# Two-layer encoder step: spatial gating, window pooling, FFNs, adaptive RMS norms

A Trainium2 kernel in Tile, and a series of changes to it. Each change is traced through the code, then its result is given.

The token columns are cut into three tiles of 384, 384 and 288, and `passes` lists which FFN chunk runs over which tiles. One list, `stream`, loads `x` blocks, weights and `ada` items in order through three `raw` slots (the `ada` items before `first_ada` through `W` slots); `do_w` splits each weight into a high and a low F32R tile in the 16-slot tag `W`, and `stream_ready` lets the stream run eight weight items ahead of `wdone`. TensorE forms three products per term into the tags `pu` and `pd` (2 + 3 banks) and uses `pm` (3 banks) for transposes and norm sums, while ScalarE and VectorE apply activations, split hidden tiles and add into `acc`. Each item writes its four `up` steps and leaves its `down` in `pending`, which `flush()` writes after the next item's first `up`, or before it where `run_ffn` flushes at a first chunk; norms, pooling and output run as generator fillers that `weave` and `finish` pull. Tile orders the engines from the data and from the slots of each tag.

## The inputs

The reference program's inputs, by name, type and shape:

~~~text
x_prompt: float32 [1, 1024, 1024]
x_sample: float32 [1, 32, 1024]
cache_pool: float32 [1, 1, 15, 1024]
c_prompt: float32 [1, 1024]
c_sample: float32 [1, 1024]
g_norm: float32 [2, 4, 1024]
w_ada: float32 [2, 1024, 6144]
b_ada: float32 [2, 6144]
sgu_w_in: float32 [1, 1024, 4096]
sgu_g_v: float32 [1, 2048]
sgu_w_s: float32 [1, 8, 128, 128]
sgu_b_s: float32 [1, 8, 128]
sgu_w_out: float32 [1, 2048, 1024]
pool_w_grp: float32 [1, 4, 256, 256]
pool_scale: float32 [1, 1024]
ffn_w_up: float32 [2, 1024, 4096]
ffn_w_down: float32 [2, 4096, 1024]
~~~

## The kernel

This version passes the check below. Parts that the changes do not touch are left out, as marked.

~~~python
from collections import deque
from contextlib import ExitStack
import concourse.bass as bass
import concourse.tile as tile
from concourse import mybir
from concourse.masks import make_identity
from concourse._compat import with_exitstack
F32 = mybir.dt.float32
F32R = mybir.dt.float32r
AF = mybir.ActivationFunctionType
ALU = mybir.AluOpType
AX = mybir.AxisListType
P = 128
D = 1024
KB = D // P
SEQ = 1024
DEC = 32
SGU = 2048
FF = 4096
EPS = 1e-6
HALO = 16
NV = 2
TILES = [(0, 384, 0), (384, 384, 0), (768, 256, DEC)]
NT = len(TILES)
W_SLOTS = 16
RAW_SLOTS = 3
WINDOWS = (2, 4, 8, 16)
# ... lines 28 to 53 left out
):
# ... lines 55 to 58 left out
    def tick(us):
        time["pe"] += us
        time["dve"] = max(time["dve"], time["pe"] - 4.0)
    def on_dve(op, fixed, rate):
        def run(out, *args, **kw):
            n = 1
            for k in out.shape[1:]:
                n *= k
            time["dve"] += fixed + n / rate
            return op(out, *args, **kw)
        return run
# ... lines 70 to 72 left out
    def pool(name, **kw):
        return ctx.enter_context(tc.tile_pool(name=name, bufs=1, reuse_waits="tile", **kw))
    const = pool("const")
    work = pool("work")
    psum = pool("psum", space=bass.MemoryType.PSUM)
    dram = pool("dram", space=bass.MemoryType.DRAM)
# ... lines 79 to 84 left out
    acc = [const.tile([P, KB, HALO + n], F32, name=f"acc{t}") for t, n in enumerate(ncol)]
    xd = [dram.tile([P, KB, n], F32, name=f"xd{t}") for t, n in enumerate(ncol)]
    vd = dram.tile([SEQ + DEC, SGU], F32, name="vd")
    LAST = [(0, 0, P), (P, 0, P), (ncol[-1] - P, P - DEC, DEC)]
    xtd = dram.tile([P, len(LAST), D], F32, name="xtd")
    ident = const.tile([P, P], F32, name="ident")
    make_identity(nc, ident)
    onesr = const.tile([P, P], F32R, name="ones")
    one = work.tile([P, 384], F32, tag="c", bufs=3, name="one")
# ... lines 94 to 96 left out
    pick = const.tile([P, 64], F32, name="pick")
    nc.vector.memset(pick, 0.0)
    nc.vector.memset(pick[:, 31:32], 1.0)
    inv = const.tile([P, 16], F32, name="inv")
    epsT = const.tile([P, 1], F32, name="eps")
    nc.vector.memset(epsT, EPS * D / P)
    eps1 = const.tile([P, 1], F32, name="eps1")
# ... lines 104 to 106 left out
    def A(t, kb, c0=0, w=None):
        w = ncol[t] - c0 if w is None else w
        return acc[t][:, kb, HALO + c0 : HALO + c0 + w]
    def room(part, t, name, dtype=F32):
        return work.tile([P, KB, ncol[t]], dtype, tag=f"h{part}{t}", bufs=1, name=name)
    def ps_up(name):
        return psum.tile([P, 512], F32, tag="pu", bufs=2, name=name)
    def ps_dn(name):
        return psum.tile([P, 512], F32, tag="pd", bufs=3, name=name)
    def ps_ms(name):
        return psum.tile([P, 512], F32, tag="pm", bufs=3, name=name)
    def t_m(name):
        return work.tile([P, 384], F32, tag="m", bufs=3, name=name)
    def t_c(name):
        return work.tile([P, 384], F32, tag="c", bufs=3, name=name)
    def t_st(name):
        return work.tile([P, 4], F32, tag="st", bufs=6, name=name)
    def t_x(name, shape):
        return work.tile(shape, F32, tag="x3", bufs=3, name=name)
    def t_raw(name):
        return work.tile([P, 1024], F32, tag="raw", bufs=RAW_SLOTS, name=name)
# ... lines 128 to 138 left out
    for i, parts in enumerate(rows):
        n = sum(k for _, k in parts)
        raw = t_m(f"row{i}")
        at = 0
        for ap, k in parts:
            nc.scalar.dma_start(raw[at : at + k, :P], ap)
            at += k
        if i == 2:
            act(out=raw[0:16, P : 2 * P], in_=raw[0:16, :P], func=AF.Silu)
        pt = ps_ms(f"rowT{i}")
        nc.tensor.transpose(pt[:, :n], raw[:n, :P], ident[:n, :n])
        if i == 2:
            nc.tensor.transpose(pt[:, 64:80], raw[0:16, P : 2 * P], ident[0:16, 0:16])
        v = const.tile([P, n], F32, name=f"vec{i}")
        nc.vector.tensor_copy(v, pt[:, :n])
        vecs.append(v)
        if i == 2:
            csil = const.tile([P, KB, NV], F32, name="csil")
            nc.vector.tensor_copy(csil, pt[:, 64:80].rearrange("p (v k) -> p k v", v=NV))
            csil32 = work.tile([P, NV, 256], F32, tag="aa", bufs=1, name="csil32").rearrange(
# ... lines 159 to 161 left out
            nc.vector.tensor_copy(csil32[:, :, 0:NV], csil)
    gT = vecs[0]
    bT = vecs[1]
    pscale = vecs[2][:, 16:24]
    gvT = vecs[2][:, 24:40]
    def g_of(l, f):
        return gT[:, (l * 4 + f) * 8 : (l * 4 + f) * 8 + 8]
    ssx = const.tile([P, 9], F32, name="ssx")
    nc.vector.memset(ssx, 1.0)
    mod = const.tile([P, 2, 48, NV], F32, name="mod")
    coef = const.tile([P, 2, 4, NV, 8], F32, name="coef")
    stream = []
    witem = {}
    def add_w(key, ap, shape):
        stream.append(("w", key, ap, shape))
    def add_ada(l, j):
        sl, q = j // 2, j % 2
        stream.append(
            (
                "ada",
                (l, sl, q),
                w_ada[l][q * 512 : (q + 1) * 512, sl * 256 : (sl + 1) * 256].rearrange(
                    "(k p) f -> p k f", p=P
                ),
                (4, 256),
            )
        )
    def add_x(b):
        if b < 8:
            ap = x_prompt[0, b * P : (b + 1) * P, :]
        else:
            ap = x_sample[0]
        stream.append(("x", b, ap, None))
    def v_item(p, q):
        return (
            ("v", p, q),
            sgu_w_in[0][q * 256 : (q + 1) * 256, SGU + p * 512 : SGU + (p + 1) * 512].rearrange(
                "(k p) f -> p k f", p=P
            ),
            (2, 512),
        )
    def w_vpiece(p):
        for q in range(4):
            add_w(*v_item(p, q))
    def w_groups(gs):
        for g in gs:
            for k in range(2):
                f = 2 * g + k
                add_w(
                    ("u", g, k),
                    sgu_w_in[0][:, f * P : (f + 1) * P].rearrange("(k p) f -> p k f", p=P),
                    (8, P),
                )
        for q in range(2):
            for g in gs:
                add_w(
                    ("o", g, q),
                    sgu_w_out[0][g * 256 : (g + 1) * 256, q * 512 : (q + 1) * 512].rearrange(
                        "(k p) d -> p k d", p=P
                    ),
                    (2, 512),
                )
    def w_chunk(n):
        l, c, _ = passes[n]
        for j in range(4):
            f = 4 * c + j
            add_w(
                ("up", n, j),
                ffn_w_up[l][:, f * P : (f + 1) * P].rearrange("(k p) f -> p k f", p=P),
                (8, P),
            )
        for q in range(4):
            add_w(
                ("dn", n, q),
                ffn_w_down[l][c * 512 : (c + 1) * 512, q * 256 : (q + 1) * 256].rearrange(
                    "(j p) d -> p j d", p=P
                ),
                (4, 256),
            )
    every = list(range(NT))
    passes = [(0, c, [t]) for t in every for c in (0, 1)]
    passes += [(0, c, every) for c in range(2, 4)]
    passes += [(0, c, [t]) for t in every for c in range(4, 8)]
    passes += [(1, c, [t]) for t in every for c in range(4)]
    passes += [(1, c, every) for c in range(4, 8)]
    rest = []
    def some_ada(n):
        for _ in range(min(n, len(rest))):
            add_ada(*rest.pop(0))
    for b in range(3):
        add_x(b)
    for q in range(4):
        if q == 3:
            for b in range(3, 6):
                add_x(b)
        for j in (8 + 2 * q, 9 + 2 * q, 2 * q, 2 * q + 1):
            add_ada(0, j)
        for p in range(2):
            add_w(*v_item(p, q))
    first_ada = len(stream)
    for b in range(6, 9):
        add_x(b)
    rest += [(0, j) for j in range(16, 48)]
    some_ada(10)
    for p in range(2, 4):
        w_vpiece(p)
        some_ada(8)
    rest += [(1, j) for j in (*range(8, 16), *range(8), *range(16, 48))]
    groups = [(g, g + 1) for g in range(0, 8, 2)]
    for i, gs in enumerate(groups):
        w_groups(gs)
        if i < 3:
            some_ada((6, 8, 8)[i])
    wide = [n for n, (l, _, tiles) in enumerate(passes) if len(tiles) > 1]
    for n in range(len(passes)):
        w_chunk(n)
        if n in wide:
            some_ada(12 if passes[n][0] == 0 else 2)
    some_ada(99)
    worder = [s[1] for s in stream if s[0] == "w"]
    wpos = {k: i for i, k in enumerate(worder)}
    wdone = set()
    raws = {}
    loads = {}
    state = {"issued": 0, "next": 0, "raw": 0}
    deferred = []
    def in_raw(k):
        return not (stream[k][0] == "ada" and k < first_ada)
    def issue():
        while state["issued"] < len(stream):
            k = state["issued"]
            kind, key, ap, shape = stream[k]
            if in_raw(k):
                if state["raw"] == RAW_SLOTS:
                    return
                state["raw"] += 1
                r = t_raw(f"raw{k}")
            else:
                r = work.tile([P, 1024], F32, tag="W", bufs=W_SLOTS, name=f"raw{k}")
            if kind == "x":
                nr = P if key < 8 else DEC
                i = nc.sync.dma_start(r[:nr, :], ap)
            else:
                i = nc.sync.dma_start(r.rearrange("p (a b) -> p a b", a=shape[0]), ap)
            raws[k] = r
            loads[key] = i.ins
            state["issued"] += 1
    def do_w(key, r):
        wh = work.tile([P, 1024], F32R, tag="W", bufs=W_SLOTS, name="wh_" + "_".join(map(str, key)))
        wl = work.tile([P, 1024], F32R, tag="W", bufs=W_SLOTS, name="wl_" + "_".join(map(str, key)))
        act(out=wh, in_=r, func=AF.Copy)
        tt(out=wl, in0=r, in1=wh.bitcast(F32), op=ALU.subtract)
        witem[key] = (wh, wl)
    ada_acc = {}
    def ada_finish(l, sl, view):
        nk = 2 * view.shape[1]
        m = mod[:, l, 2 * sl : 2 * sl + nk, :].rearrange("p (s h) v -> p s h v", h=2)
        b = bT[:, l * 48 + 2 * sl : l * 48 + 2 * sl + nk].rearrange("p (s h) -> p s h", h=2)
        tt(out=m, in0=view, in1=b.unsqueeze(3).broadcast_to([P, nk // 2, 2, NV]), op=ALU.add)
        which, k0 = sl // 4, 2 * (sl % 4)
        slot = {1: (0, 0), 2: (1, 1), 4: (2, 2), 5: (3, 3)}.get(which)
        if slot is not None:
            cf, gi = slot
            for v in range(NV):
                stt(
                    out=coef[:, l, cf, v, k0 : k0 + nk],
                    in0=mod[:, l, 2 * sl : 2 * sl + nk, v],
                    scalar=1.0 if cf in (0, 2) else 0.0,
                    in1=g_of(l, gi)[:, k0 : k0 + nk],
                    op0=ALU.add,
                    op1=ALU.mult,
                )
    def do_ada_pe(l, sl, q, r):
        if q == 0:
            ada_acc[0] = ps_ms(f"ada{l}_{sl}")
        pa = ada_acc[0]
        for c in range(4):
            mm(
                pa[32 * c : 32 * c + 32, :256],
                csil32[:, 4 * q + c, :],
                r[:, c * 256 : (c + 1) * 256],
                start=q == 0,
                stop=q == 1,
                tile_position=(0, 32 * c),
                skip_group_check=True,
            )
        if q == 0:
            return
        s = t_m(f"adas{l}_{sl}")
        act(out=s[:, :256], in_=pa[:, :256], func=AF.Copy)
        def fold():
            pb = ps_ms(f"adat{l}_{sl}")
            for h in range(2):
                nc.tensor.transpose(pb[:, h * P : (h + 1) * P], s[:, h * P : (h + 1) * P], ident)
            red = t_st(f"adar{l}_{sl}")
            nc.vector.tensor_reduce(
                out=red.rearrange("p (h m) -> p h m", h=2),
                in_=pb[:, :256].rearrange("p (h c m) -> p h m c", h=2, c=4)[:, :, 0:NV, :],
                op=ALU.add,
                axis=AX.X,
            )
            ada_finish(l, sl, red.rearrange("p (s h m) -> p s h m", s=1, h=2))
        deferred.append(fold)
    def do_ada(l, sl, q, r):
        if q == 0:
            ada_acc[0] = work.tile([P, NV, 256], F32, tag="aa", bufs=1, name=f"aa{l}_{sl}")
# ... lines 368 to 398 left out
            def fold2():
                pb = ps_ms(f"adat{l}_{sl}")
                nc.tensor.transpose(pb[:, :P], s[:, :P], ident)
                ada_finish(
                    l,
                    sl - 3,
                    pb[:, :P].rearrange("p (v h m) -> p m h v", v=NV, h=2)[:, 0:4],
                )
            deferred.append(fold2)
        deferred.append(fold)
    def run_deferred():
        for _ in range(len(deferred)):
            deferred.pop(0)()
# ... lines 412 to 433 left out
    def stream_ready():
        k = state["next"]
        if k >= len(stream):
            return False
        if stream[k][0] == "w":
            i = wpos[stream[k][1]] - W_SLOTS // 2
            return i < 0 or worder[i] in wdone
        return True
    def stream_step():
        k = state["next"]
        kind, key, ap, shape = stream[k]
        issue()
        run_deferred()
        r = raws.pop(k)
        if kind == "w":
            do_w(key, r)
        elif kind == "ada":
            (do_ada_pe if k < first_ada else do_ada)(*key, r)
        else:
            do_x(key, r)
        state["next"] += 1
        if in_raw(k):
            state["raw"] -= 1
        issue()
    def need_w(key):
        while key not in witem:
            assert stream_ready(), key
            stream_step()
        return witem[key]
    def need_ada(l, which):
        k = max(i for i, s in enumerate(stream) if s[0] == "ada" and s[1] == (l, which * 4 + 3, 1))
        while state["next"] <= k:
            assert stream_ready()
            stream_step()
        run_deferred()
        run_deferred()
    def w_finish(key):
        wdone.add(key)
    fillers = deque()
    sticky = []
    gates = {}
    def pull(force=False):
        def open_(f):
            return force or gates.get(f[0], 0.0) <= time["pe"]
# ... lines 478 to 482 left out
        else:
            f = next((f for f in list(fillers)[:2] if open_(f)), None)
            if f is None:
                return False
        try:
            step = next(f[1])
        except StopIteration:
            fillers.remove(f)
            return True
        if step is True:
# ... lines 493 to 496 left out
    def weave(streams=1):
        if streams:
            n = 0
            run_deferred()
            while n < streams and stream_ready():
                stream_step()
                n += 1
        while time["dve"] < time["pe"] and fillers:
            if not pull():
                break
    def finish(tag):
        while any(f[0] == tag for f in fillers):
            pull(True)
    def spread(t, ss, tag, out, dg):
# ... lines 511 to 528 left out
    class Stat:
        def __init__(self, t, tag, split=True):
            self.t, self.tag, self.n, self.split = t, tag, ncol[t], split
        def square(self, k, src=None):
# ... lines 533 to 551 left out
            if k + w == KB and self.split:
                self.parts = [
                    work.tile([P, 384], F32R, tag=g, bufs=3, name=f"s{g}_{self.tag}") for g in "cm"
# ... lines 555 to 565 left out
        def finish(self, out):
            n = self.n
            yield 1.2
            pn = ps_ms(f"pn_{self.tag}")
            for i, x in enumerate(self.parts):
                mm(pn[:, :n], onesr, x[:, :n], start=i == 0, stop=i == 1)
            tick(0.4)
            q = t_m(f"q_{self.tag}")[:, :n]
            r = work.tile([P, 384], F32, tag="rr", bufs=2, name=f"r_{self.tag}")[:, :n]
            act(out=r, in_=pn[:, :n], func=AF.Abs_reciprocal_sqrt, scale=1.0 / D)
            act(out=q, in_=r, func=AF.Square)
            yield 2.5
            stt(out=q, in0=pn[:, :n], scalar=-0.5 / D, in1=q, op0=ALU.mult, op1=ALU.mult)
            stt(out=r, in0=q, scalar=1.5, in1=r, op0=ALU.add, op1=ALU.mult)
            out.append(r)
            yield False
# ... lines 582 to 585 left out
        def load(k2):
            xos[k2] = t_x(f"xo_{tag}_{k2}", [P, 2, n])
            nc.sync.dma_start(xos[k2], xd[t][:, 2 * k2 : 2 * k2 + 2, :])
# ... lines 589 to 616 left out
    def modulate(st, l, cf, sh, keep=False):
        t = st.t
        got = []
        yield from st.finish(got)
        yield from apply(t, l, cf, sh, got[0])
# ... lines 622 to 647 left out
    def first_norm(t):
        n = ncol[t]
        nb = 3
        cp = t_c(f"r_h0_{t}")
        got = []
        yield from spread(t, ssx[:, 3 * t : 3 * t + nb], f"h0_{t}", got, cp)
        act(out=cp[:, :n], in_=got[0][:, :n], func=AF.Copy)
        yield "statistics"
        yield from apply(t, 0, 0, 0, cp, keep=True)
    def products(ps, n, terms):
        last = len(terms) - 1
        tick(3 * len(terms) * (0.004 + n / 2265.0))
        for i, (wh, wl, rh, rl) in enumerate(terms):
            mm(ps[:, :n], wh, rh, start=i == 0, stop=False)
            mm(ps[:, :n], wh, rl, start=False, stop=False)
            mm(ps[:, :n], wl, rh, start=False, stop=i == last)
    ssqv = const.tile([P, 9, 4], F32, name="ssqv")
# ... lines 665 to 687 left out
    def v_end(ps, p, b):
        m = P if b < 8 else DEC
        vt = t_x(f"vt{p}_{b}", [P, 512])
        z = ps
        if b == 8:
            act(out=vt[:m, :], in_=ps[m : 2 * m, :], func=AF.Copy)
            tt(out=vt[:m, :], in0=vt[:m, :], in1=ps[:m, :], op=ALU.add)
            z = vt
        act(out=vt[:m, :], in_=z[:m, :], func=AF.Gelu_apprx_tanh)
        act(out=ps[:m, :], in_=vt[:m, :], func=AF.Square, accum_out=ssqv[:m, b, p : p + 1])
        nc.sync.dma_start(vd[b * P : b * P + m, p * 512 : (p + 1) * 512], vt[:m, :])
    def statistics(h):
        while next(h) != "statistics":
            pass
    def stream_to(kind, key):
        k = max(i for i, s in enumerate(stream) if s[0] == kind and s[1] == key)
        while state["next"] <= k:
            stream_step()
        run_deferred()
# ... lines 707 to 712 left out
    for q in range(4):
        stream_to("w", ("v", 0, q))
        next(h0)
        stream_to("w", ("v", 1, q))
        next(h0)
        if q < 2:
            stream_to("ada", (0, q + 1, 1))
        elif q == 2:
            stream_to("x", 5)
            statistics(h1)
            stream_to("ada", (0, 3, 1))
        else:
            stream_to("x", 8)
            statistics(h2)
        for ps, (p, b) in zip(early_ps, early):
            v_mm(ps, p, b, (2 * q, 2 * q + 1))
    for h in (h0, h1):
        for _ in h:
            pass
    for ps, (p, b) in zip(early_ps, early):
        v_end(ps, p, b)
    for _ in h2:
        pass
    hs = []
    for half in range(2):
        x = work.tile([P, 384], F32R, tag="rr", bufs=2, name=f"hs{half}")[:, : 8 * DEC].rearrange(
            "p (k n) -> p k n", k=4
        )
        ks = slice(4 * half, 4 * half + 4)
        nc.vector.tensor_copy(x[:, :, 0:DEC], hh[NT - 1][:, ks, 256 : 256 + DEC])
        nc.vector.tensor_copy(x[:, :, DEC:], hl[NT - 1][:, ks, 256 : 256 + DEC])
        hs.append(x)
    rv = const.tile([P, 9], F32, name="rv")
    rms = const.tile([P, 9, 2], F32, name="rms")
    def v_rms(t):
        c = slice(3 * t, 3 * t + 3)
        x, m, q = rv[:, c], rms[:, c, 0], rms[:, c, 1]
        nc.vector.tensor_reduce(out=x, in_=ssqv[:, c, :], op=ALU.add, axis=AX.X)
        ts(m, x, 1.0 / SGU, EPS, op0=ALU.mult, op1=ALU.add)
        act(out=x, in_=m, func=AF.Sqrt)
        nc.vector.reciprocal(out=x, in_=x)
        tt(out=q, in0=x, in1=x, op=ALU.mult)
        stt(out=q, in0=q, scalar=-0.5, in1=m, op0=ALU.mult, op1=ALU.mult)
        stt(out=x, in0=q, scalar=1.5, in1=x, op0=ALU.add, op1=ALU.mult)
    v_order = [(1, 2)]
    v_order += [(p, b) for p in range(2) for b in range(3, 9)]
    v_order += [(p, b) for p in range(2, 4) for b in range(9)]
    for p, b in v_order:
        ps = ps_dn(f"pv{p}_{b}")
        v_mm(ps, p, b, range(KB))
        v_end(ps, p, b)
        if p == 2 and b < NT:
            with tc.issue_after(loads[("v", 2, 3)]):
                nc.sync.dma_start(xd[b], acc[b][:, :, HALO:])
        if p == 3 and b % 3 == 2:
            v_rms(b // 3)
        weave()
    def sgu_state():
        for q in range(4):
            vs = t_x(f"vst{q}", [P, 512])
            nc.sync.dma_start(vs[:DEC, :], vd[SEQ : SEQ + DEC, q * 512 : (q + 1) * 512])
            gb = t_x(f"gvb{q}", [P, 512])
            nc.sync.dma_start(
                gb[:DEC, :], sgu_g_v[0, q * 512 : (q + 1) * 512].partition_broadcast(DEC)
            )
            stt(
                out=vs[:DEC, :],
                in0=vs[:DEC, :],
                scalar=rv[:DEC, 8:9],
                in1=gb[:DEC, :],
                op0=ALU.mult,
                op1=ALU.mult,
            )
            nc.sync.dma_start(state_sgu_sample[0, 0, :, q * 512 : (q + 1) * 512], vs[:DEC, :])
            yield False
    fillers.append(("state", sgu_state()))
    pending = []
    def flush():
        while pending:
            pending.pop(0)()
    def t_hid(kind, name):
        return work.tile([P, 384], F32R, tag="h" + kind, bufs=5, name=name)
    def split(dst_hi, dst_lo, src, n):
        act(out=dst_hi[:, :n], in_=src[:, :n], func=AF.Copy)
        tt(out=dst_lo[:, :n], in0=src[:, :n], in1=dst_hi[:, :n].bitcast(F32), op=ALU.subtract)
    def accumulate(t, d, ps, first):
        n = ncol[t]
        if first:
            act(out=A(t, d), in_=ps[:, :n], func=AF.Copy)
        else:
            tt(out=A(t, d), in0=A(t, d), in1=ps[:, :n], op=ALU.add)
    def up_terms(wkey, t):
        wh, wl = need_w(wkey)
        return [
            (wh[:, k * P : (k + 1) * P], wl[:, k * P : (k + 1) * P], hh[t][:, k, :], hl[t][:, k, :])
            for k in range(KB)
        ]
    sgu_stack = ExitStack()
    sgu = sgu_stack.enter_context(tc.tile_pool(name="sgu", bufs=1, reuse_waits="tile"))
    def sgu_group(g):
        raw = sgu.tile([P, P], F32, tag="ws", bufs=1, name=f"ws{g}")
        nc.sync.dma_start(raw, sgu_w_s[0, g])
        bb = sgu.tile([P, P], F32, tag="bs", bufs=3, name=f"bs{g}")
        nc.sync.dma_start(bb, sgu_b_s[0, g].partition_broadcast(P))
        pt = ps_ms(f"wsT{g}")
        nc.tensor.transpose(pt[:, :P], raw, ident)
        wt = sgu.tile([P, P], F32, tag="wt", bufs=3, name=f"wt{g}")
        nc.vector.tensor_copy(wt, pt[:, :P])
        nc.vector.memset(wt[64:P, 0:64], 0.0)
        return wt, bb
    def sgu_item(gs, t, mix, after):
        n = ncol[t]
        col0, npr, nsm = TILES[t]
        nch = npr // P
        hid = []
        vls, wrs = {}, {}
        def inputs(g):
            wt, _ = mix[g]
            vl = vls[g] = t_x(f"vl{g}_{t}", [P, 3, 256])
            nc.sync.dma_start(
                vl[:, :nch, :],
                vd[col0 : col0 + npr, g * 256 : (g + 1) * 256].rearrange("(c p) d -> p c d", p=P),
            )
            if nsm:
                nc.sync.dma_start(
                    vl[:nsm, nch, :], vd[SEQ : SEQ + nsm, g * 256 : (g + 1) * 256]
                )
            wr = wrs[g] = t_m(f"wr{g}_{t}")
            for c in range(nch):
                b = col0 // P + c
                ts(wr[:, c * P : (c + 1) * P], wt, rv[:, b : b + 1], None, op0=ALU.mult)
            if nsm:
                ts(wr[:nsm, npr : npr + nsm], wt[:nsm, :nsm], rv[:nsm, 8:9], None, op0=ALU.mult)
        def up(g, k):
            f = 2 * g + k
            if k == 0:
                inputs(g)
            vl, wr, bb = vls[g], wrs[g], mix[g][1]
            ps = ps_up(f"pu{g}_{t}_{k}")
            products(ps, n, up_terms(("u", g, k), t))
            if t == NT - 1:
                w_finish(("u", g, k))
            u = t_m(f"u{g}_{t}_{k}")
            act(out=u[:, :n], in_=ps[:, :n], func=AF.Gelu_apprx_tanh)
            sp = ps_up(f"psp{g}_{t}_{k}")
            tick(0.24 * nch + 0.2)
            for c in range(nch):
                mm(
                    sp[:, c * P : (c + 1) * P],
                    vl[:, c, k * P : (k + 1) * P],
                    wr[:, c * P : (c + 1) * P],
                    start=True,
                    stop=True,
                )
            if nsm:
                mm(
                    sp[:, npr : npr + nsm],
                    vl[:nsm, nch, k * P : (k + 1) * P],
                    wr[:nsm, npr : npr + nsm],
                    start=True,
                    stop=True,
                )
            s = t_m(f"s{g}_{t}_{k}")
            stt(
                out=s[:, :npr].rearrange("p (c j) -> p c j", j=P),
                in0=sp[:, :npr].rearrange("p (c j) -> p c j", j=P),
                scalar=gvT[:, f : f + 1],
                in1=bb.unsqueeze(1).broadcast_to([P, nch, P]),
                op0=ALU.mult,
                op1=ALU.add,
            )
            if nsm:
                stt(
                    out=s[:, npr : npr + nsm],
                    in0=sp[:, npr : npr + nsm],
                    scalar=gvT[:, f : f + 1],
                    in1=bb[:, :nsm],
                    op0=ALU.mult,
                    op1=ALU.add,
                )
            tt(out=s[:, :n], in0=s[:, :n], in1=u[:, :n], op=ALU.mult)
            a, b = t_hid("h", f"ush{g}_{t}_{k}"), t_hid("l", f"usl{g}_{t}_{k}")
            split(a, b, s, n)
            hid.append((a, b))
        def down():
            for d in range(KB):
                ps = ps_dn(f"po{gs[0]}_{t}_{d}")
                terms = []
# ... lines 901 to 916 left out
        for j in range(4):
            up(gs[j // 2], j % 2)
            weave()
            if j == 0:
                flush()
        pending.append(down)
    def ffn_item(p, t, after):
        l, c, tiles = passes[p]
        last = t == tiles[-1]
        n = ncol[t]
        hid = []
        def up(j):
            ps = ps_up(f"pf{l}_{c}_{t}_{j}")
            products(ps, n, up_terms(("up", p, j), t))
            if last:
                w_finish(("up", p, j))
            r = t_m(f"r{l}_{c}_{t}_{j}")
            act(out=r[:, :n], in_=ps[:, :n], func=AF.Relu)
            a, b = t_hid("h", f"fh{l}_{c}_{t}_{j}"), t_hid("l", f"fl{l}_{c}_{t}_{j}")
            act(out=r[:, :n], in_=r[:, :n], func=AF.Square)
            split(a, b, r, n)
            hid.append((a, b))
        def down():
            for d in range(KB):
                ps = ps_dn(f"pg{l}_{c}_{t}_{d}")
                wh, wl = need_w(("dn", p, d // 2))
                terms = []
                for j in range(4):
                    o = j * 256 + (d % 2) * P
                    a, b = hid[j]
                    terms.append((wh[:, o : o + P], wl[:, o : o + P], a[:, :n], b[:, :n]))
                products(ps, n, terms)
                accumulate(t, d, ps, c == 0)
                if d == 0 and after is not None:
                    st = Stat(t, f"rf{l}_{t}", l == 0 or t < NT - 1)
                if after is not None:
                    st.square(d)
                    if l == 1 and t == NT - 1:
                        scale_last(d)
                        if d > 0:
                            turn_last(d - 1)
                if last and d % 2 == 1:
                    w_finish(("dn", p, d // 2))
                weave(d % 2)
            if after is not None:
                after(st)
        for j in range(4):
            up(j)
            weave()
            if j == 0:
                flush()
        pending.append(down)
    last_ps = {}
    def scale_last(d):
        t = NT - 1
        if d == 0:
            last_ps["x"] = room("h", 0, "xlast").rearrange("p k n -> p (k n)").rearrange(
                "p (b d) -> p b d", d=D
            )
            for i, (_, r0, nr) in enumerate(LAST):
                nc.sync.dma_start(last_ps["x"][r0 : r0 + nr, i, :], xtd[r0 : r0 + nr, i, :])
        for c0, w, v in segs[t]:
            a = A(t, d, c0, w)
            act(out=a, in_=a, func=AF.Copy, scale=coef[:, 1, 3, v, d : d + 1])
    def turn_last(d):
        half = d // 4
        for i, (c0, _, _) in enumerate(LAST):
            if d % 4 == 0:
                take = ps_up if half == 0 and i < 2 else (ps_ms if half == 0 or i < 2 else ps_dn)
                last_ps[(i, half)] = take(f"yT{i}_{half}")
            nc.tensor.transpose(
                last_ps[(i, half)][:, (d % 4) * P : (d % 4 + 1) * P], A(NT - 1, d, c0, P), ident
            )
# ... lines 990 to 1011 left out
    def to_ffn0(st):
        fillers.append((f"ffn0_{st.t}", mix_to_ffn(st, 0)))
    for gs in groups:
        mix = {g: sgu_group(g) for g in gs}
# ... lines 1016 to 1020 left out
    def to_pool(st):
# ... lines 1022 to 1024 left out
        def run():
# ... lines 1026 to 1085 left out
                            nc.tensor.transpose(
                                pt[:16, i * P : (i + 1) * P], src[:, half * 4 + i, :], ident
                            )
                        nc.vector.tensor_copy(so[:16, :], pt[:16, :])
                        nc.sync.dma_start(out_ap[:, half * 512 : (half + 1) * 512], so[1:16, :])
                    yield False
            parts = [(acc[t][:, :, 0 : HALO + npr], npr, 0, "p")]
            if nsm:
                parts.append((pool_ext["e"], nsm, npr, "s"))
            for src, w, dst0, nm in parts:
                for g in range(4):
                    cur = src[:, 2 * g : 2 * g + 2, :]
                    lo = 0
                    step = 1
                    for lev in range(g + 1):
                        nxt = t_x(f"win{t}{nm}{g}_{lev}", [P, 2, HALO + w])
                        lo += step
                        tt(
                            out=nxt[:, :, lo:],
                            in0=cur[:, :, lo:],
                            in1=cur[:, :, lo - step : HALO + w - step],
                            op=ALU.add,
                        )
                        cur = nxt
                        step *= 2
                        yield True
                    body = cur[:, :, HALO:]
                    hsrc = src[:, 2 * g : 2 * g + 2, HALO:]
                    dst = acc[t][:, 2 * g : 2 * g + 2, HALO + dst0 : HALO + dst0 + w]
                    win = WINDOWS[g]
                    first = t == 0
                    if first:
                        tt(
                            out=cur[:, :, HALO : HALO + win],
                            in0=cur[:, :, HALO : HALO + win],
                            in1=inv[:, 0:win].unsqueeze(1).broadcast_to([P, 2, win]),
                            op=ALU.mult,
                        )
                        tt(
                            out=dst[:, :, 0:win],
                            in0=cur[:, :, HALO : HALO + win],
                            in1=hsrc[:, :, 0:win],
                            op=ALU.subtract,
                        )
                    o = win if first else 0
                    stt(
                        out=dst[:, :, o:],
                        in0=body[:, :, o:],
                        scalar=1.0 / win,
                        in1=hsrc[:, :, o:],
                        op0=ALU.mult,
                        op1=ALU.subtract,
                    )
                    yield g != 3
            sp = Stat(t, f"rp_{t}")
            for g in range(4):
                yield 0.5
                tick(8 * (0.01 + n / 1220.0))
                if g % 2 == 0:
                    wg = work.tile([P, 2, 256], F32, tag="aa", bufs=1, name=f"wg{t}_{g}")
                else:
                    wg = late.tile([P, 2, 256], F32, tag="wg", bufs=1, name=f"wg{t}_{g}")
                nc.sync.dma_start(wg, pool_w_grp[0, g].rearrange("(k p) d -> p k d", p=P))
                pss = []
                for e in range(2):
                    ps = ps_dn(f"pp{t}_{g}_{e}")
                    for k in range(2):
                        mm(ps[:, :n], wg[:, k, e * P : (e + 1) * P], A(t, 2 * g + k), start=k == 0, stop=k == 1)
                    pss.append(ps)
                for e in range(2):
                    d = 2 * g + e
                    act(out=A(t, d), in_=pss[e][:, :n], func=AF.Copy, scale=pscale[:, d : d + 1])
                    sp.square(d)
            yield from mix_to_ffn(sp, 1)
        fillers.append((f"ffn1_{t}", run()))
    def run_ffn(l, after):
        for p, (pl, c, tiles) in enumerate(passes):
            if pl != l:
                continue
            for t in tiles:
                if c == 0:
                    if any(f[0] == f"ffn{l}_{t}" for f in fillers):
                        flush()
                    finish(f"ffn{l}_{t}")
                ffn_item(p, t, after if c == 7 else None)
    run_ffn(0, to_pool)
    def to_out(st):
        t = st.t
        col0, npr, nsm = TILES[t]
        blocks = [
            (c * P, P, y_prompt[0, col0 + c * P : col0 + (c + 1) * P, :]) for c in range(npr // P)
        ]
        if nsm:
            blocks.append((npr, nsm, y_sample[0]))
        def last():
            turn_last(KB - 1)
            pn = ps_dn("pn_last")
            nb = len(LAST)
            for i, (c0, _, _) in enumerate(LAST):
                mm(
                    pn[:, 2 * i : 2 * i + 2],
                    st.sq[:, 0, c0 : c0 + P],
                    ones[:, 0:2],
                    start=True,
                    stop=True,
                )
            sums = pn[:, : 2 * nb].rearrange("p (b c) -> p b c", c=2)[:, :, 0]
            ms, r, q = (t_st(f"{x}_last")[:, :nb] for x in ("ms", "r", "q"))
            act(out=r, in_=sums, func=AF.Abs_reciprocal_sqrt, bias=eps1, scale=1.0 / D)
            ts(ms, sums, 1.0 / D, EPS, op0=ALU.mult, op1=ALU.add)
            tt(out=q, in0=r, in1=r, op=ALU.mult)
            stt(out=q, in0=q, scalar=-0.5, in1=ms, op0=ALU.mult, op1=ALU.mult)
            stt(out=r, in0=q, scalar=1.5, in1=r, op0=ALU.add, op1=ALU.mult)
            xt = last_ps["x"]
            dsts = [dst for _, _, dst in blocks]
            for i, (_, r0, nr) in enumerate(LAST):
                rows = slice(r0, r0 + nr)
                for half in range(2):
                    d = slice(half * 512, half * 512 + 512)
                    stt(
                        out=xt[rows, i, d],
                        in0=last_ps[(i, half)][rows, :],
                        scalar=r[rows, i : i + 1],
                        in1=xt[rows, i, d],
                        op0=ALU.mult,
                        op1=ALU.add,
                    )
                    nc.sync.dma_start(dsts[i][:, d], xt[rows, i, d])
            yield False
        def run():
            need_ada(1, 5)
            if t == NT - 1:
                yield from last()
                return
            yield from residual(st, 1, 3, f"r2_1_{t}", [], store=False, stat=False)
            yield 0.5
            for c0, w, dst in blocks:
                tick(1.0)
                yo = t_raw(f"yo{t}_{c0}")
                for half in range(2):
                    pt = ps_ms(f"yT{t}_{c0}_{half}")
                    for i in range(4):
                        nc.tensor.transpose(pt[:w, i * P : (i + 1) * P], A(t, half * 4 + i, c0, w), ident)
                    act(out=yo[:w, half * 512 : (half + 1) * 512], in_=pt[:w, :], func=AF.Copy)
                nc.sync.dma_start(dst, yo[:w, :])
                yield False
        fillers.append((f"out_{t}", run()))
    run_ffn(1, to_out)
    flush()
    for t in range(NT):
        finish(f"out_{t}")
_INS = [
    "x_prompt", "x_sample", "cache_pool", "c_prompt", "c_sample", "g_norm", "w_ada", "b_ada",
    "sgu_w_in", "sgu_g_v", "sgu_w_s", "sgu_b_s", "sgu_w_out", "pool_w_grp", "pool_scale",
    "ffn_w_up", "ffn_w_down",
]
_OUTS = [
    ((1, SEQ, D), "float32"),
    ((1, DEC, D), "float32"),
    ((1, 1, 15, D), "float32"),
    ((1, 1, DEC, SGU), "float32"),
    ((1, 1, 15, D), "float32"),
]
def kernel(**inputs):
# ... lines 1250 to 1258 left out
    for name in _INS:
        a = _np.ascontiguousarray(inputs[name])
        arrays[f"in_{name}_dram"] = a
        args.append(
            nc.dram_tensor(
                f"in_{name}_dram", a.shape, _mybir.dt.from_np(a.dtype), kind="ExternalInput"
            ).ap()
        )
    for i, (shape, dtype) in enumerate(_OUTS):
        dt = _mybir.dt.from_np(_np.dtype(dtype))
        args.append(nc.dram_tensor(f"out_{i}_dram", shape, dt, kind="ExternalOutput").ap())
# ... lines 1270 to 1274 left out
~~~

## The check

Each version is built for the chip and then run in the instruction-level simulator with its race detector on. The run must end, and the outputs must be finite and agree with the reference within bounds. A version can fail by a data race (a PSUM bank conflict among them), a semaphore race, a deadlock, NaN or inf, wrong values, a read of memory that it has not written, or a refusal by the build. The simulator fills memory that was never written with NaN and refuses most reads of bytes that still belong to an earlier tile. Tile gives a tile its slot at its first write; tiles of one tag take their slots in the order in which the code first writes them, while other ready work may be reordered; a deadlock over slots is found when the kernel is built.

## Change 1, to the kernel above

~~~diff
--- before.py
+++ after.py
@@ -240,10 +240,10 @@
             )
     every = list(range(NT))
     passes = [(0, c, [t]) for t in every for c in (0, 1)]
-    passes += [(0, c, every) for c in range(2, 4)]
-    passes += [(0, c, [t]) for t in every for c in range(4, 8)]
-    passes += [(1, c, [t]) for t in every for c in range(4)]
-    passes += [(1, c, every) for c in range(4, 8)]
+    passes += [(0, c, every) for c in range(2, 5)]
+    passes += [(0, c, [t]) for t in every for c in (5, 6, 7)]
+    passes += [(1, c, [t]) for t in every for c in (0, 1, 2)]
+    passes += [(1, c, every) for c in range(3, 8)]
     rest = []
     def some_ada(n):
         for _ in range(min(n, len(rest))):
@@ -276,7 +276,7 @@
     for n in range(len(passes)):
         w_chunk(n)
         if n in wide:
-            some_ada(12 if passes[n][0] == 0 else 2)
+            some_ada(8 if passes[n][0] == 0 else 2)
     some_ada(99)
     worder = [s[1] for s in stream if s[0] == "w"]
     wpos = {k: i for i, k in enumerate(worder)}
@@ -1164,8 +1164,7 @@
                 continue
             for t in tiles:
                 if c == 0:
-                    if any(f[0] == f"ffn{l}_{t}" for f in fillers):
-                        flush()
+                    flush()
                     finish(f"ffn{l}_{t}")
                 ffn_item(p, t, after if c == 7 else None)
     run_ffn(0, to_pool)
~~~

The change makes chunk 4 of layer 0 and chunk 3 of layer 1 all-tile passes, spreads `ada` items eight per wide layer-0 pass, and flushes unconditionally at first chunks. Two things are to be checked: whether both `q` halves of each started `ada` slice are consumed before `wg` takes the `aa` slot, and whether layer 0's last reads of `hh[t]` and `hl[t]` precede their layer-1 rewrite.

After 10 + 8 + 8 items, `rest` holds 6 of layer 0 and 48 of layer 1. The SGU groups take 6, 8 and 8, which leaves `j` = 16 to 47. The wide layer-0 passes are now `n` = 6, 7 and 8, with 8 items each: 16–23, 24–31 and 32–39. Every call starts on an even `j` and ends on an odd one, so each slice gets `q == 0` and `q == 1` together. Item 40 stands behind the weights of pass 27. The first `to_pool` follows pass 11, and the last pool filler is finished before pass 24. The stream holds no `ada` item between passes 9 and 27, so `aa` is free for `wg`.

Each tile meets chunks 0 and 1, 2 to 4, and 5 to 7 of layer 0, once each. `(0, 7, [t])` is its last layer-0 entry, and its `up` calls are written before its `down`. Among the tile's layer-0 FFN passes only that `down` calls `after(st)`, and `to_pool` queues `ffn1_{t}` there. Each `up_terms` read of layer 0 therefore precedes the rewrite in the code, and `room`, with `bufs=1`, hands over the slot after those reads.

Verdict: it passes the check.

Result: the version passed the check.

## Change 2, to the kernel above

~~~diff
--- before.py
+++ after.py
@@ -812,11 +812,11 @@
     def sgu_group(g):
         raw = sgu.tile([P, P], F32, tag="ws", bufs=1, name=f"ws{g}")
         nc.sync.dma_start(raw, sgu_w_s[0, g])
-        bb = sgu.tile([P, P], F32, tag="bs", bufs=3, name=f"bs{g}")
+        bb = sgu.tile([P, P], F32, tag="bs", bufs=2, name=f"bs{g}")
         nc.sync.dma_start(bb, sgu_b_s[0, g].partition_broadcast(P))
         pt = ps_ms(f"wsT{g}")
         nc.tensor.transpose(pt[:, :P], raw, ident)
-        wt = sgu.tile([P, P], F32, tag="wt", bufs=3, name=f"wt{g}")
+        wt = sgu.tile([P, P], F32, tag="wt", bufs=2, name=f"wt{g}")
         nc.vector.tensor_copy(wt, pt[:, :P])
         nc.vector.memset(wt[64:P, 0:64], 0.0)
         return wt, bb
~~~

The change reduces the `bs` and `wt` tags in `sgu_group` from three slots to two. Two things are to be checked: whether every read of one pair's `wt` and `bb` tiles can finish without work that waits on the next pair's tiles, and whether the `pm` bank of `wsT{g}` and the single `ws` slot are freed in time when the copy into `wt` waits for a slot.

`groups` holds pairs, and `mix = {g: sgu_group(g) for g in gs}` writes two `bs` and two `wt` tiles per pair. `wt` is read by the `ts` lines of `inputs`, `bb` by the `stt` lines of `up`. Both run directly inside `sgu_item`; only `down` goes to `pending`, and it reads the `hid` tiles. The pair's last item flushes the previous item's `down` after `j == 0`, so of five `hh` and five `hl` slots enough come free for its own four pairs. All readers of a pair thus stand in the code before the next `sgu_group` call and need nothing written after it. The old tiles are freed and the two slots pass on.

In `sgu_group`, the transpose reads `raw` and writes `wsT{g}`; it needs no `wt` slot. The single `ws` slot is therefore free again once that transpose is done. A copy that waits for `wt` keeps its `pm` bank, so two of the three banks are held for a pair. The awaited readers use `pu` banks and `m` slots, so the held `pm` banks do not stop them.

Verdict: it passes the check.

Result: the version passed the check.

## Change 3, on top of change 1

~~~diff
--- before.py
+++ after.py
@@ -276,7 +276,7 @@
     for n in range(len(passes)):
         w_chunk(n)
         if n in wide:
-            some_ada(8 if passes[n][0] == 0 else 2)
+            some_ada(12 if passes[n][0] == 0 else 2)
     some_ada(99)
     worder = [s[1] for s in stream if s[0] == "w"]
     wpos = {k: i for i, k in enumerate(worder)}
@@ -1164,7 +1164,8 @@
                 continue
             for t in tiles:
                 if c == 0:
-                    flush()
+                    if any(f[0] == f"ffn{l}_{t}" for f in fillers):
+                        flush()
                     finish(f"ffn{l}_{t}")
                 ffn_item(p, t, after if c == 7 else None)
     run_ffn(0, to_pool)
~~~

The change raises the `ada` items streamed after each wide layer-0 pass from eight to twelve and again flushes only when the tile's filler is queued. Two things are to be checked: whether the stream leaves no half-consumed `ada` slice in `aa` when `wg` is written there, and whether each `ffn{l}_{t}` filler has been queued and finished before `ffn_item` reads `hh[t]` and `hl[t]`.

The SGU groups leave `j` = 16 to 47 of layer 1, 32 items. `some_ada` takes `min(n, len(rest))`, so the wide passes 6, 7 and 8 stream 12, 12 and 8: items 16–27, 28–39 and 40–47. Each call starts on an even `j` and ends on an odd one, and nothing is left for layer 1. All of them stand before `("up", 9, 0)`, while the first pool step is queued after pass 11. When `wg` is written, every slice has had both halves and `aa` has no open tile. `need_ada(1, 5)` finds its item long passed.

`to_pool` appends `ffn1_{t}` when the `down` of `(0, 7, [t])` ends. For tiles 0 and 1 that `down` is flushed after `j == 0` of the next tile's pass `(0, 5, ...)`. Tile 2's is pending when layer 1 begins; it is written by the `flush()` before `finish("ffn1_0")` or by the one inside pass 18, and tile 2's chunk 0 is pass 24. `finish` pulls until the tag has left `fillers`, which happens only at `StopIteration`. A missing tag therefore means a finished filler, and skipping `flush()` loses nothing. For layer 0, the first six passes and the conditional flush are those of the kernel above.

Verdict: it passes the check.

Result: the version passed the check.

## Change 4, on top of change 1

~~~diff
--- before.py
+++ after.py
@@ -271,12 +271,12 @@
     for i, gs in enumerate(groups):
         w_groups(gs)
         if i < 3:
-            some_ada((6, 8, 8)[i])
+            some_ada((0, 12, 12)[i])
     wide = [n for n, (l, _, tiles) in enumerate(passes) if len(tiles) > 1]
     for n in range(len(passes)):
         w_chunk(n)
         if n in wide:
-            some_ada(8 if passes[n][0] == 0 else 2)
+            some_ada(9 if passes[n][0] == 0 else 2)
     some_ada(99)
     worder = [s[1] for s in stream if s[0] == "w"]
     wpos = {k: i for i, k in enumerate(worder)}
@@ -791,7 +791,7 @@
         while pending:
             pending.pop(0)()
     def t_hid(kind, name):
-        return work.tile([P, 384], F32R, tag="h" + kind, bufs=5, name=name)
+        return work.tile([P, 384], F32R, tag="h" + kind, bufs=5 if kind == "h" else 4, name=name)
     def split(dst_hi, dst_lo, src, n):
         act(out=dst_hi[:, :n], in_=src[:, :n], func=AF.Copy)
         tt(out=dst_lo[:, :n], in0=src[:, :n], in1=dst_hi[:, :n].bitcast(F32), op=ALU.subtract)
~~~

The change streams zero, twelve and twelve `ada` items after the first three SGU groups and nine per wide layer-0 pass, and cuts `hl` to four slots. Two things are to be checked: whether a fifth `hl` tile can get its slot when `up(0)` is written before the pending `down`, and whether no `ada` slice in `aa` is half consumed when the pool step writes `wg`.

`up(0)` first writes its `hl` tile in `split`, away from `c == 0` before the `flush()` that writes the pending `down`, whose four tiles fill the four slots. That `down` needs `dn` weights, `pd` banks and its own finished pairs, not the fifth tile. Taken alone, the slot comes free after `d == 7`.

`rest` holds 6 items of layer 0 and 48 of layer 1. The groups take 0, 12 and 12, so 18 of layer 1 go: 8–15, 0–7, 16 and 17. The wide passes 6, 7 and 8 then take 18–26, 27–35 and 36–44. Item 44 is slice 22 with `q == 0` and holds the one `aa` slot; item 45 stands behind the weights of pass 27.

After pass 11, tile 0's pool step waits for `aa` to write `wg`, and its `pp0_0` banks hold back every later `pd` tile. Stalled `down` steps keep `hl` and `W` slots. Pass 18 needs this pool step, yet at least 78 of the 80 weight items of passes 18 to 27 must go through 8 `W` pairs before item 45 can be loaded through `raw`. Item 45 waits for `wg`, and `wg` waits for item 45.

Verdict: it deadlocks.

Result: the version deadlocked.

~~~text
DeadlockException: Deadlock detected!
Tile wg0_3_13299 (needed by I-13300, InstDMACopy from kernel.py::1148) is waiting for a slot of tag 'wg' of pool 'late' (bufs=1); all of that tag's slots are held by wg0_1_12934.
Tile wg0_0_12876 (needed by I-12877, InstDMACopy from kernel.py::1148) is waiting for a slot of tag 'aa' of pool 'work' (bufs=1); all of that tag's slots are held by aa1_22_10385.
Tile fl0_6_2_0_12924 (needed by I-12927, InstTensorTensor from kernel.py::68) is waiting for a slot of tag 'hl' of pool 'work' (bufs=4); all of that tag's slots are held by fl0_5_2_0_12585, fl0_5_2_1_12790, fl0_5_2_2_12828, fl0_5_2_3_12866.
[cut]
~~~
